# A change to a kernel

A Trainium2 kernel in Tile. Each change is traced through the code before it is run; then its result is given, and at the end why.

## The inputs

From the reference program:

~~~python
D_MODEL = 1024
BATCH = 1
SEQ = 256
DEPTH = 1
HG_HEADS = 4
HG_HEAD_K = 128
HG_HEAD_V = 128
HG_KEY = HG_HEADS * HG_HEAD_K
HG_VAL = HG_HEADS * HG_HEAD_V
GLA_HEADS = 4
GLA_HEAD_K = 64
GLA_HEAD_V = 128
GLA_KEY = GLA_HEADS * GLA_HEAD_K
GLA_VAL = GLA_HEADS * GLA_HEAD_V
GLA_GATE_RANK = 16
GLA_GATE_NORMALIZER = 16.0
MIX_WIDTH = HG_VAL + GLA_VAL
IN_SPLITS = (HG_KEY, HG_KEY, HG_VAL, HG_VAL, GLA_KEY, GLA_KEY, GLA_VAL, GLA_GATE_RANK, GLA_VAL)
IN_WIDTH = sum(IN_SPLITS)
CHUNK = 64
PEER_HEADS = 8
PEER_N_KEYS = 128
PEER_N_EXPERTS = PEER_N_KEYS * PEER_N_KEYS
PEER_QUERY_DIM = 256
PEER_HALF = PEER_QUERY_DIM // 2
PEER_TOPK = 16
PEER_BLOCK = 128
EPS = 1e-6
N_BRANCH = 4
BRANCH_W = D_MODEL // 2
DN_HEADS = 4
DN_DK = BRANCH_W // DN_HEADS
DN_DV = BRANCH_W // DN_HEADS
DN_CHUNK = 64
CONV_W = 4
GM_GROUPS = 4
GM_CH = BRANCH_W // GM_GROUPS
GM_CHUNK = 128
SW_HEADS = 8
SW_KV_HEADS = 2
SW_HD = BRANCH_W // SW_HEADS
SW_WINDOW = 128
SW_BLOCK = 128
MEM_LEN = 256
def setup_inputs(seed=0):
    out = dict(first_inputs(seed))
    for name, value in second_inputs(seed + 1).items():
        if name != "x":
            out[name + "_2"] = value
    return out
def setup_inputs(seed=0):
    import zlib
    import numpy as np
    out = dict(_drawn_inputs(seed))
    spreads = {}
    factors = {'hg_lower_logits': 4.292,
     'hg_norm_g': 3.03,
     'gla_norm_g': 2.877,
     'norm_mem_2': 6.334,
     'sinks_2': 120.897,
     'dn_norm_2': 4.532,
     'gm_norm_2': 8.0,
     'spatial_b_2': 5.462,
     'norm2_g': 2.878}
    for name, (base, spread) in spreads.items():
        noise = np.random.default_rng([zlib.crc32(name.encode()), seed]).standard_normal(out[name].shape)
        drawn = base * np.exp(spread * noise) if base else spread * noise
        out[name] = __import__('jax').numpy.asarray(drawn.astype(out[name].dtype))
    for name, factor in factors.items():
        out[name] = (out[name] * factor).astype(out[name].dtype)
    return out
~~~

## The kernel

This version passes the check below. Parts that the changes do not touch are left out, as marked.

~~~python
from contextlib import ExitStack
import numpy as np
import concourse.bass as bass
import concourse.tile as tile
from concourse import mybir
from concourse._compat import with_exitstack
F32 = mybir.dt.float32
F32R = mybir.dt.float32r
BF = mybir.dt.bfloat16
I32 = mybir.dt.int32
U32 = mybir.dt.uint32
AF = mybir.ActivationFunctionType
OP = mybir.AluOpType
AX = mybir.AxisListType
PSUM = bass.MemoryType.PSUM
P = 128
T = 256
NB = T // P
D = 1024
# ... lines 20 to 28 stand in the diff
LEVELS = (1, 2, 4, 8, 16, 32, 64)
C_N1, C_NP, C_NM, C_BG, C_HG, C_CW, C_SB = 0, 8, 16, 24, 26, 34, 82
C_END = 86
# ... lines 32 to 41 stand in the diff
    live = list(gens)
    while live:
        for g in list(live):
            try:
                next(g)
            except StopIteration:
                live.remove(g)
def weave(main, fill, rate):
    due, more, i = 0.0, True, 0
    for waits in main:
        if waits is True:
            next(fill)
            yield
            continue
        due += rate(i) if callable(rate) else rate
        i += 1
        while more and due >= 1.0:
            due -= 1.0
            try:
                next(fill)
            except StopIteration:
                more = False
        yield
    yield from fill
def pace(main, step, fills, gap):
    now, wake = 0.0, {f: 0.0 for f in fills}
    def go(f):
        try:
            r = next(f)
            wake[f] = now + (gap if r is None else step if r is True else r)
        except StopIteration:
            del wake[f]
    for waits in main:
        if waits is not True:
# ... lines 76 to 80 left out
    while wake:
        now = max(now, min(wake.values()))
        go(min(wake, key=wake.get))
def until(d, *keys):
    for _ in range(10000):
        if all(k in d for k in keys):
            return
        yield True
    raise KeyError(keys)
def chain(*gens):
    for g in gens:
        yield from g
@with_exitstack
def kernel_body(ctx, tc, I, out, dbg=None):
    nc = tc.nc
    dbg = dbg or {}
    V, S, G, TE = nc.vector, nc.scalar, nc.gpsimd, nc.tensor
    cpool = ctx.enter_context(tc.tile_pool(name="consts", bufs=1))
    big = ctx.enter_context(tc.tile_pool(name="big", bufs=N_SLOT))
# ... lines 100 to 112 stand in the diff
    raw, parts = {}, {}
    state = {"next": 0, "cut": 0, "depth": 8, "ahead": N_PAIR - 2, "share": 2}
    def is_split(i):
# ... lines 116 to 118 left out
    def load_to(n, queue=nc.sync):
        while state["next"] < min(n, 4 * G_END):
            i = state["next"]
            raw[i] = slot(f"w{i}")
            queue.dma_start(out=raw[i], in_=I["wts"][4 * STREAM[i // 4] + i % 4])
            state["next"] += 1
    def cut(x, hi, lo, eng=None):
        S.copy(hi, x)
        (eng or V).tensor_tensor(out=lo, in0=x, in1=hi.bitcast(F32), op=OP.subtract)
    def cut_to(n, eng=None):
        for i in range(state["cut"], min(n, state["next"])):
            if is_split(i):
                if i // 4 in (Z_GV, G_O2 + 1):
                    hi, lo = slot(f"wh{i}", F32R), slot(f"wl{i}", F32R)
                else:
                    wp = pair(f"wp{i}", F32R)
                    hi, lo = wp[:, :1024], wp[:, 1024:]
                cut(raw[i], hi, lo, eng or (G if state["pool"] and i % state["share"] == 0 else V))
                parts[i] = chunks(hi), chunks(lo)
        state["cut"] = max(state["cut"], min(n, state["next"]))
    def wt(g, c):
        i = 4 * g + c // 2
        load_to(i + 1 + state["depth"])
        cut_to(i + 1 + state["ahead"])
# ... lines 143 to 147 left out
    xr = [slot(f"x{b}") for b in range(NB)]
    mats = cpool.tile([P, 4, P], F32, name="mats")
    ident, tri, low, up = [mats[:, i] for i in range(4)]
    chan = cpool.tile([P, C_END], F32, name="chan")
    lvl = cpool.tile([P, 7, P], F32, name="lvl")
    w_low = slot("w_low")
    w_glow, w_gup = w_low[:, :KC * 16].rearrange("p (c n) -> p c n", c=KC), w_low[:16, 512:768]
    rows = cpool.tile([P, R_END], F32, name="rows")
    nc.sync.dma_start(out=xr[0], in_=xv[:, 0])
    nc.sync.dma_start(out=mats, in_=I["mats"])
    nc.sync.dma_start(out=xr[1], in_=xv[:, 1])
    nc.sync.dma_start(out=chan, in_=I["chan"])
    load_to(4)
    nc.sync.dma_start(out=w_glow, in_=I["w_glow"].rearrange("p (c n) -> p c n", c=KC))
    nc.sync.dma_start(out=w_gup, in_=I["gla_w_gate_up"][0])
    load_to(6)
    nc.sync.dma_start(out=rows, in_=I["rows"][:, :R_END].to_broadcast([P, R_END]))
    load_to(8)
    nc.sync.dma_start(out=lvl, in_=I["lvl"])
    def row(i, name, queue=S):
        t = slot(name)
        queue.dma_start(out=t, in_=I["gains"][i:i + 1].to_broadcast([P, D]))
# ... lines 170 to 177 left out
    G.iota(iota16, pattern=[[1, 16]], base=0, channel_multiplier=0, allow_small_or_imprecise_dtypes=True)
    def bank(name, tag="pj"):
        return psum.tile([P, 512], F32, tag=tag, name=name)
    def bank4(name, tag="ps"):
        return bank(name, tag).rearrange("p (a b) -> p a b", b=P)
    def small(name, *shape, dt=F32, bufs=2):
        return work.tile([P, *shape], dt, tag=name, name=name, bufs=bufs)
    def rstd(ss, n, scale, name, eps=EPS):
        t = small(f"rsa{n}", n)
        V.tensor_scalar(t, ss, scale, eps, op0=OP.mult, op1=OP.add)
        r = small(f"rsb{n}", n)
        if state["pool"]:
            G.tensor_tensor(out=r, in0=t, in1=mhalf.to_broadcast([P, n]), op=OP.pow)
            return r
        ri, u = r.bitcast(I32), small(f"rsc{n}", n)
        V.tensor_single_scalar(ri, t.bitcast(I32), 1, op=OP.logical_shift_right)
        V.tensor_scalar(ri, ri, -1.0, float(0x5F3759DF), op0=OP.mult, op1=OP.add)
        for _ in range(3):
            V.scalar_tensor_tensor(u, r, -0.5, r, op0=OP.mult, op1=OP.mult)
# ... lines 197 to 203 stand in the diff
        S.activation(j[:, :width], x, AF.Square, accum_out=ss)
        return rstd(ss, 1, 1.0 / width, name)
    def rstd2(ss):
        t = small("rst2", 2)
        V.tensor_scalar(t[:, 0:1], ss[:, 0:1], ss[:, 1:2], EPS, op0=OP.add, op1=OP.add)
        G.tensor_tensor(out=t[:, 1:2], in0=t[:, 0:1], in1=mhalf, op=OP.pow)
        return t[:, 1:2]
    def halves_rstd(x, junk, adds, meanwhile=lambda: None):
        ss = small("ssh", 2)
        for nh in range(2):
            s = slice(nh * 512, (nh + 1) * 512)
            adds[nh](s)
            S.activation(junk[:, s], x[:, s], AF.Square, scale=D ** -0.5, accum_out=ss[:, nh:nh + 1])
# ... lines 217 to 219 left out
    def transposed(x, put, n=KC, scale=None):
        for h in range(n // 4):
            pt = bank4("pt")
            for c in range(4):
                cc = 4 * h + c
                if scale is None:
# ... lines 226 to 231 stand in the diff
    def put_into(dst):
        def put(h, pt):
            o = dst[:, 4 * h:4 * h + 4]
# ... lines 235 to 239 left out
    def gained(o, pt, gain, h):
        V.tensor_tensor(out=o, in0=pt, in1=gain[:, 4 * h:4 * h + 4, None].to_broadcast([P, 4, P]), op=OP.mult)
    def mm3(ps, first, second, start, stop):
        (fh, fl), (sh, sl) = first, second
        TE.matmul(ps, fh, sh, start=start, stop=False)
        TE.matmul(ps, fh, sl, start=False, stop=False)
        TE.matmul(ps, fl, sh, start=False, stop=stop)
    def proj_tok(g, xT, name, n=KC, c0=0, w0=0):
        ps = bank(name)
        for c in range(n):
            x = xT(c0 + c)
            if isinstance(x, tuple):
# ... lines 252 to 257 stand in the diff
    def proj_chan(ps, g, cb, xT):
        s = slice(cb * P, (cb + 1) * P)
        for c in range(KC):
            x = xT(c)
            if isinstance(x, tuple):
# ... lines 263 to 268 stand in the diff
        V.tensor_scalar(xs, x, r, None, op0=OP.mult)
# ... lines 270 to 280 stand in the diff
                for c in range(4):
                    S.activation(t[:, c], pt[:, c], AF.Copy, scale=chan[:, C_N1 + 4 * h + c:C_N1 + 4 * h + c + 1])
            cut(t, xh[h][:, :, tb], xl[h][:, :, tb])
        xs = scaled(xr[b], f"n1{b}")
# ... lines 285 to 288 left out
    def xT_of(b):
        def f(c):
            return tuple(t[c // 4][:, c % 4, b * P:(b + 1) * P] for t in (xh, xl))
        return f
# ... lines 293 to 297 left out
    def bounds():
        V.tensor_tensor(out=lb[:, 0], in0=l0, in1=l1, op=OP.max)
        V.tensor_tensor(out=lb[:, 1], in0=l0, in1=lb[:, 0], op=OP.subtract)
        V.tensor_tensor(out=lb[:, 2], in0=l1, in1=lb[:, 0], op=OP.subtract)
        S.activation(lb[:, 1:3], lb[:, 1:3], AF.Exp)
        V.tensor_tensor(out=lb[:, 3], in0=lb[:, 1], in1=lb[:, 2], op=OP.add)
        V.reciprocal(lb[:, 4], lb[:, 3])
        V.tensor_tensor(out=fb, in0=lb[:, 2], in1=lb[:, 4], op=OP.mult)
        V.tensor_scalar(fb, fb, 0.5, None, op0=OP.mult)
        V.tensor_tensor(out=fa, in0=lb[:, 1], in1=lb[:, 4], op=OP.mult)
# ... lines 308 to 316 stand in the diff
        ps = bank(name)
        for j in range(2):
            proj_chan(ps[:, j * T:(j + 1) * T], g, 2 * hh + j, xT_all)
        return ps
    def by_block(ap, b):
        return ap.rearrange("p (j b t) -> p j b t", j=2, b=NB)[:, :, b]
    def front_chan():
        two = psum.tile([P, 2, 512], F32, tag="acc", bufs=1, name="hf")
        pss = [bank("hf"), bank("hf"), two[:, 0], two[:, 1]]
        for c in range(KC):
            for cb in range(4):
                mm3(pss[cb][:, :T], [w[:, cb * P:(cb + 1) * P] for w in wt2(G_IN, c)], xT_all(c), c == 0, c == KC - 1)
        for h in range(4):
            th = small("th", 512)[:, :T]
            S.activation(th, pss[h][:, :T], AF.Tanh, scale=0.5)
            for b in range(NB):
                t = th[:, b * P:(b + 1) * P]
                V.tensor_scalar(f1[b][:, h], t, fb[:, h:h + 1], fa[:, h:h + 1], op0=OP.mult, op1=OP.add)
                V.tensor_scalar(k1[b][:, h], t, nfb[:, h:h + 1], fb[:, h:h + 1], op0=OP.mult, op1=OP.add)
        yield
        state["ahead"] = N_PAIR - 2
        ps = bank("glow")
        for c in range(KC):
            mm3(ps[:16, :T], [w[:, c] for w in gls], xT_all(c), c == 0, c == KC - 1)
        glow = slot("glow")[:16, :T]
        V.tensor_copy(glow, ps[:16, :T])
        for hh in range(2):
            ps = chan_pair(G_IN + 1, hh, "hq")
            th = small("th", 512)
            S.activation(th, ps, AF.Tanh, scale=0.5)
            ph = slot("ph")[:, :512]
            S.activation(ph, ps, AF.Copy, scale=0.5)
            for b in range(NB):
                V.scalar_tensor_tensor(q1[b][:, 2 * hh:2 * hh + 2], by_block(th, b), 1.0, by_block(ph, b),
                                       op0=OP.add, op1=OP.mult)
            if hh == 0:
# ... lines 353 to 355 left out
                za, zm = small("th", 512), slot("zm")[:, :512]
                for j in range(2):
# ... lines 358 to 360 left out
                    V.tensor_scalar(zm[:, s], pz[:, s], bg, 0.0, op0=OP.add, op1=OP.min)
                S.activation(za, za, AF.Exp, scale=-1.0)
                S.activation(za, za, AF.Ln, bias=one)
                V.tensor_tensor(out=zm, in0=zm, in1=za, op=OP.subtract)
                for b in range(NB):
                    S.activation(f1[b][:, 4:6], by_block(zm, b), AF.Exp, scale=1.0 / 16.0)
            yield
        ps = chan_pair(G_IN + 2, 0, "gq")
        for b in range(NB):
            S.activation(q1[b][:, 4:6], by_block(ps, b), AF.Copy, scale=64.0 ** -0.5)
        yield
        ps = chan_pair(G_IN + 2, 1, "gk")
        for b in range(NB):
            S.copy(k1[b][:, 4:6], by_block(ps, b))
        yield
    def gate_tok(dst, ps, gain):
        th = small("th", 512)
        S.activation(th, ps, AF.Tanh, scale=0.5)
        V.scalar_tensor_tensor(th, th, 1.0, ps, op0=OP.add, op1=OP.mult)
        V.tensor_tensor(out=dst, in0=th.rearrange("p (h d) -> p h d", h=4),
                        in1=gain[:, None, :].to_broadcast([P, 4, P]), op=OP.mult)
    def front_both(g, put):
        ps = [bank("vg") for _ in range(NB)]
        for c in range(KC):
            w = wt2(g, c)
            for b in range(NB):
                mm3(ps[b], xT_of(b)(c), w, c == 0, c == KC - 1)
            yield
        for b in range(NB):
            put(b, ps[b])
        yield
    def front_v(half):
# ... lines 393 to 401 stand in the diff
        return (h, 0, P) if h < 4 else (4 + (h - 4) // 2, 64 * (h % 2), 64 * (h % 2) + 64)
    def halves(t, m):
        v = t.rearrange("p a (n two m) -> p a n two m", two=2, m=m)
        return v[:, :, :, 0], v[:, :, :, 1]
# ... lines 406 to 414 stand in the diff
        fill.memset(kl, 0.0)
        todo = []
        def scores(level, kt, qt):
            m = LEVELS[level - 1] if level else 0
            for i0, hs in ((0, (0, 1, 2, 3)), (4, (4, 6)), (6, (5, 7))):
                ps = bank4("lv")
                n = len(hs)
                ps, o = ps[:, :n], sc[:, i0:i0 + n]
# ... lines 423 to 428 left out
                for j, h in enumerate(hs):
                    t, p0, p1 = head_rows(h)
# ... lines 431 to 436 stand in the diff
                    V.copy_predicated(o, m.bitcast(I32), ps)
                else:
# ... lines 439 to 442 left out
        for m in LEVELS:
            sh = [P, 6, P // (2 * m), m]
            (p0, p1), (s0, _) = halves(pfx, m), halves(sfx, m)
            V.tensor_tensor(out=halves(ql, m)[1], in0=halves(q, m)[1], in1=p1, op=OP.mult)
            if m > 1:
                V.tensor_tensor(out=halves(kl, m)[0], in0=halves(k, m)[0], in1=s0, op=OP.mult)
# ... lines 449 to 451 left out
            for _ in range(lag):
                yield
            scores(1 + LEVELS.index(m), kl if m > 1 else k, ql)
# ... lines 455 to 458 left out
        if b + 1 < NB:
            V.tensor_tensor(out=kl, in0=k, in1=sfx, op=OP.mult)
        if b:
            V.tensor_tensor(out=ql, in0=q, in1=pfx, op=OP.mult)
# ... lines 463 to 469 stand in the diff
                TE.transpose(pt[:, t - g0], kl[:, t], ident)
            S.copy(ql[:, g0:g1], pt[:, :g1 - g0])
        yield
        for g in range(2):
            pt = bank4("st_p")
            for hh in range(4):
                t, p0, p1 = head_rows(4 * g + hh)
                TE.matmul(pt[p0:p1, hh], ql[:, t, p0:p1], v1[b][:, 4 * g + hh], start=True, stop=True)
# ... lines 478 to 481 left out
                    p0 = 64 * (hh % 2)
                    S.copy(s1[p0:p0 + 64, 4 + hh], pt[p0:p0 + 64, hh])
# ... lines 484 to 490 stand in the diff
            po = bank4("o1")
            pos.append(po)
            for hh in range(4):
                h = 4 * g + hh
# ... lines 495 to 500 stand in the diff
        for g, po in enumerate(pos):
            sq = small("th", 512).rearrange("p (a b) -> p a b", a=4)
            S.activation(sq, po, AF.Square)
            V.tensor_reduce(out=ss[:, 4 * g:4 * g + 4], in_=sq, axis=AX.X, op=OP.add)
            if b == 0:
                rs.append(rstd(ss[:, 4 * g:4 * g + 4], 4, 1.0 / P, "on"))
                if g == 0:
                    V.tensor_tensor(out=mixes[g], in0=po, in1=og[b][:, 0:4], op=OP.mult)
        if b:
            r8 = rstd(ss, 8, 1.0 / P, "on")
            rs = r8[:, 0:4], r8[:, 4:8]
        for g, (m, r) in enumerate(zip(mixes, rs)):
            if b or g:
# ... lines 514 to 526 stand in the diff
                if nh == 0:
# ... lines 528 to 534 stand in the diff
    gw = [cpool.tile([P, 8, 16], F32, name=f"gw{b}") for b in range(NB)]
    act = cpool.tile([P, 8, 16], F32, name="act")
    hn, hnT, rowt, score = {}, {}, {}, {}
# ... lines 538 to 543 left out
    def peer_norm(b):
        if b:
            hn[b] = slot(f"hn{b}")
            r = row_rstd(xr[b], D, "n2", hn[b])
            V.scalar_tensor_tensor(hn[b], xr[b], r, rowt["n2"], op0=OP.mult, op1=OP.mult)
        else:
            r = rstd2(score["ss"])
            for s in (slice(0, 512), slice(512, D)):
                V.scalar_tensor_tensor(hn[b][:, s], xr[b][:, s], r, rowt["n2"][:, s], op0=OP.mult, op1=OP.mult)
        hnT[b] = slot3(f"hnT{b}", 8)
        yield
        yield from transposed(hn[b], put_into(hnT[b]))
# ... lines 556 to 559 left out
        V.max(out=vals[:, o], in_=src)
        V.max_index(idxs[:, o], vals[:, o], src)
    def peer_scores(b, h):
        if b and (b, h // 4) not in score:
            score[b, h // 4] = slot3(f"score{h // 4}", 8)
# ... lines 565 to 571 stand in the diff
        yield
        psc = bank4("psc")
        for j in range(2):
            k = 2 * h + j
            TE.matmul(psc[:, j], qT[:, j], rowt["sk"][k // 8][:, k % 8], start=True, stop=True)
        s = score[b, h // 4][:, 2 * (h % 4):2 * (h % 4) + 2] if b else small("sc2", 2, P)
        S.copy(s, psc[:, :2])
        score[b, "of", h] = s[:, 0], s[:, 1]
        yield
    def first_scores():
        ps = [bank("pq"), bank("pq")]
        qT = [small("qT", 2, P)[:, j] for j in range(2)]
        for j in range(2):
            proj_chan(ps[j][:, :P], G_Q, j, lambda c: hnT[0][:, c])
# ... lines 586 to 589 left out
        score[0, "of", 0] = psc
    routed = {}
    def peer_select(b, h):
        yield from until(score, (b, "of", h))
        s = score[b, "of", h]
# ... lines 595 to 599 left out
        cand = small("cand", 16, 16, bufs=1)
        best, pos = small("best", 16), small("pos", 16, dt=U32)
        V.tensor_tensor(out=cand, in0=tv[:, 0, :, None].to_broadcast([P, 16, 16]),
                        in1=tv[:, 1, None, :].to_broadcast([P, 16, 16]), op=OP.add)
        flat = cand.rearrange("p a b -> p (a b)")
        tif = small("tif", 2, 16, dt=BF)
        def places(c0, c1):
# ... lines 607 to 613 left out
            oh = small("oh", 2, 16, 16, bufs=1, dt=BF)[:, :, :n]
# ... lines 615 to 617 left out
            V.tensor_reduce(out=sel, in_=oh, axis=AX.X, op=OP.add)
            V.scalar_tensor_tensor(idx[b][:, h, c], sel[:, 0], 128.0, sel[:, 1], op0=OP.mult, op1=OP.add)
        top8(flat, best, pos, 0)
        V.tensor_copy(tif, ti)
        first = (b, h) == (0, 0)
        if first:
# ... lines 624 to 627 left out
        S.activation(nm, best[:, 0:1], AF.Copy, scale=-1.0)
        S.activation(ex, best, AF.Exp, bias=nm, accum_out=es)
        places(8 if first else 0, 16)
        routed[b, h] = True
        yield
        V.reciprocal(es, es)
        V.tensor_scalar(gw[b][:, h], ex, es, None, op0=OP.mult)
        routed[b, h, "w"] = True
        yield
    def gather(b, h, s):
        t = pair("uv")
        G.indirect_dma_start(out=t, out_offset=None, in_=I["peer_uv"],
# ... lines 640 to 692 stand in the diff
            V.tensor_tensor(out=x[:, s], in0=x[:, s], in1=a.rearrange("p a n -> p (a n)")[:, s], op=OP.add)
        def scale(s):
            V.scalar_tensor_tensor(x[:, s], x[:, s], r, nf[:, s], op0=OP.mult, op1=OP.mult)
        r = halves_rstd(x, junk, (add, add))
        cut_to(4 * Z_GV + 1, G)
        yield
        r2 = halves_rstd(x, junk, (scale, scale), lambda: cut_to(4 * Z_GV + 2, V))
        dump("x2", x, lambda d: d[b * P:(b + 1) * P])
        dr = small("dg", P, bufs=3)
        V.tensor_scalar(dr, ident, r2, None, op0=OP.mult)
        cut_to(4 * Z_GV + 4, G)
# ... lines 704 to 710 left out
        yield from transposed(x, put, scale=dr)
    def peer_out(b):
        V.tensor_tensor(out=xr[b], in0=xr[b], in1=acc[b].rearrange("p a n -> p (a n)"), op=OP.add)
        r = row_rstd(xr[b], D, "nf")
        yield
        V.scalar_tensor_tensor(xr[b], xr[b], r, rowt["nf"], op0=OP.mult, op1=OP.mult)
        dump("x2", xr[b], lambda d: d[b * P:(b + 1) * P])
        yield
    mk, mv = {}, {}
    def memory():
        memT = []
        for b in range(NB):
            t = slot(f"mem{b}")
# ... lines 724 to 731 left out
        for b in range(NB):
            ps = bank("mk")
            for j in range(4):
                proj_chan(ps[:, j * P:(j + 1) * P], G_MEM, j, lambda c: memT[b][:, c])
# ... lines 736 to 738 left out
        for b in range(NB):
            ps = yield from proj_tok(G_MEM + 1, lambda c: memT[b][:, c], "mv")
# ... lines 741 to 794 left out
        ps = bank("swk")
# ... lines 796 to 809 left out
        ps = bank(name)
# ... lines 811 to 835 left out
        V.tensor_tensor(out=z, in0=ba[:, 4:8], in1=rows[:, R_DT:R_DT + 4], op=OP.add)
        V.scalar_tensor_tensor(g, z, -1.0, z, op0=OP.mult, op1=OP.min)
        S.activation(g, g, AF.Exp)
        S.activation(g, g, AF.Ln, bias=one)
# ... lines 840 to 843 left out
        V.scalar_tensor_tensor(g, z, 0.0, g, op0=OP.max, op1=OP.add)
        V.scalar_tensor_tensor(g, g, -1.0, nea, op0=OP.mult, op1=OP.mult)
        V.tensor_scalar(beta, beta, 0.5, 0.5, op0=OP.mult, op1=OP.add)
        yield
        ps = bank4("gc")
# ... lines 849 to 855 left out
        V.tensor_tensor(out=ekd, in0=ps[:, 0, 4:8], in1=gc, op=OP.subtract)
        S.activation(egc, gc, AF.Exp)
        S.activation(ekd, ekd, AF.Exp)
        V.tensor_scalar(hb, beta, 0.5, None, op0=OP.mult)
# ... lines 860 to 865 left out
        S.activation(dL, dL, AF.Exp, scale=-1.0)
        yield
        V.scalar_tensor_tensor(nbe, beta, -1.0, egc, op0=OP.mult, op1=OP.mult)
        V.tensor_tensor(out=dT, in0=dT, in1=tri[:, None, :].to_broadcast([P, 4, P]), op=OP.mult)
        V.tensor_tensor(out=dL, in0=dL, in1=low[:, None, :].to_broadcast([P, 4, P]), op=OP.mult)
        return beta, egc, ekd, nbe, hb, dT, dL
    st = {}
    def deltanet(b):
# ... lines 874 to 880 left out
        ps = bank4("l2p")
# ... lines 882 to 906 left out
        pq = bank4("kq")
# ... lines 908 to 910 left out
        V.tensor_tensor(out=dT, in0=pq, in1=dT, op=OP.mult)
# ... lines 912 to 921 left out
        V.tensor_tensor(out=X[:, 4:8], in0=idb, in1=Lm, op=OP.subtract)
# ... lines 923 to 991 left out
        V.tensor_reduce(out=ss, in_=o[:, 4:8], axis=AX.X, op=OP.add)
# ... lines 993 to 1019 left out
            V.tensor_tensor(out=y, in0=y, in1=B2[z, "of", b], op=OP.mult)
# ... lines 1021 to 1026 left out
        yield from transposed(y, put, n=4)
# ... lines 1028 to 1044 left out
        ps = bank4("sp")
# ... lines 1046 to 1054 left out
    def sliding(b):
        yield from until(B2, ("swq", b))
        q = B2["swq", b]
        sc = slot3("sws", 8)
# ... lines 1059 to 1075 left out
        V.tensor_reduce(out=m, in_=sc, axis=AX.X, op=OP.max)
        V.scalar_tensor_tensor(m, m, sc_, sk, op0=OP.mult, op1=OP.max)
        V.tensor_scalar(nm, m, -1.0, None, op0=OP.mult)
        V.tensor_tensor(out=es, in0=sk, in1=m, op=OP.subtract)
# ... lines 1080 to 1085 left out
        V.tensor_tensor(out=su, in0=su, in1=es, op=OP.add)
# ... lines 1087 to 1111 left out
        V.tensor_tensor(out=y.rearrange("p (h d) -> p h d", h=8), in0=po.rearrange("p (h d) -> p h d", h=8),
                        in1=su[:, :, None].to_broadcast([P, 8, 64]), op=OP.mult)
# ... lines 1114 to 1150 left out
        V.tensor_tensor(out=y.rearrange("p (h d) -> p h d", h=4), in0=po,
                        in1=su[:, :, None].to_broadcast([P, 4, P]), op=OP.mult)
# ... lines 1153 to 1158 left out
        for nh in range(2):
# ... lines 1160 to 1164 left out
    def merge(n):
        order = [(nh, b) for nh in range(2) for b in range(NB)] if n < 3 else [
            (nh, b) for b in range(NB) for nh in range(2)]
        for nh, b in order:
            yield from until(yT, (b, n))
            ps = yield from proj_tok(G_GATE + 3 * n + 2, lambda c: (yT[b, n][0][:, c], yT[b, n][1][:, c]), "up", n=4, w0=4 * nh)
            s = slice(nh * 512, (nh + 1) * 512)
            gt = gates[b, n][:, s]
            if n == 0:
                if nh == 0:
                    mg[b] = slot(f"mg{b}")
                V.scalar_tensor_tensor(mg[b][:, s], gt, 1.0, ps, op0=OP.add, op1=OP.mult)
            else:
                V.scalar_tensor_tensor(gt, gt, 1.0, ps, op0=OP.add, op1=OP.mult)
                V.tensor_tensor(out=mg[b][:, s], in0=mg[b][:, s], in1=gt, op=OP.add)
            yield
    fin = {}
    def finish_T(b):
        fin[b] = slot3(f"mh{b}", 8, P, F32R), slot3(f"ml{b}", 8, P, F32R)
        def put(h, pt):
            hi, lo = [t[:, 4 * h:4 * h + 4] for t in fin[b]]
            S.activation(hi, pt, AF.Copy, scale=0.5)
            V.scalar_tensor_tensor(lo, pt, 0.5, hi.bitcast(F32), op0=OP.mult, op1=OP.subtract)
        yield from transposed(mg[b], put)
    def finish(b):
        mh, ml = fin[b]
        o = slot(f"o{b}")
        ss = small("ssh", 2)
        for nh in range(2):
            ps = yield from proj_tok(G_O2 + nh, lambda c: (mh[:, c], ml[:, c]), "o2")
            S.activation(small("th", 512), ps, AF.Square, scale=D ** -0.5, accum_out=ss[:, nh:nh + 1])
            if nh:
                r = rstd2(ss)
            s = slice(nh * 512, (nh + 1) * 512)
            V.tensor_tensor(out=o[:, s], in0=ps, in1=rowt["np"][:, s], op=OP.mult)
            yield
        for nh in range(2):
            s = slice(nh * 512, (nh + 1) * 512)
            V.scalar_tensor_tensor(o[:, s], o[:, s], r, xr[b][:, s], op0=OP.mult, op1=OP.add)
            nc.sync.dma_start(out=out[0][b * P:(b + 1) * P, s], in_=o[:, s])
        yield
    def both(f, *a, **k):
        for b in range(NB):
            yield from f(*a, b, **k)
    n0, n1 = norm1(0), norm1(1)
    for g, n in ((n0, 0), (n1, 0), (n0, 0), (n1, 1), (n0, 1), (n1, 2), (n0, 3), (n1, 4)):
        next(g, None)
        cut_to(n)
    run(n0, n1)
    bounds()
    state.update(ahead=3, share=3)
    run(front_chan())
# ... lines 1217 to 1232 stand in the diff
    def block2_consts():
        rowt["nf"] = row(1, "row_nf")
        wsm = [slot3(f"wsm{i}", 3, 264) for i in range(3)]
# ... lines 1236 to 1241 left out
        swT = slot3("swT", 4)
        S.dma_start(out=swT, in_=I["swT"].rearrange("p (g t) -> p g t", g=4))
        V.tensor_tensor(out=swT, in0=swT, in1=tri[:, None, :].to_broadcast([P, 4, P]), op=OP.mult)
# ... lines 1245 to 1259 stand in the diff
            yield from peer_scores(1, h)
        yield from step(block2_consts)
        state["depth"] = 4
        yield from memory()
        yield from until(routed, ("out", 0))
        yield from pre2(0)
        yield from small_proj(0)
        yield from qkv(0)
        yield from q_proj(G_SWQ, "swq", 0)
        yield from q_proj(G_XMQ, "xmq", 0)
        state["depth"] = 0
        yield from deltanet(0)
# ... lines 1272 to 1282 stand in the diff
    state["ahead"] = -1
    lo, sp = last_out(1), chain(spatial_u(Z_GU, "gmu", [0]), spatial_u(Z_GV, "gmv", [0]))
    next(lo)
    for _ in range(4):
        next(sp)
    next(lo)
    for _ in range(2):
        next(sp)
    run(lo, sp)
    state.update(depth=4, ahead=3)
    run(spatial_u(Z_GU, "gmu", [1]))
    run(spatial_u(Z_GV, "gmv", [1]))
    def tail_main():
        yield from small_proj(1)
        yield from qkv(1)
        yield from q_proj(G_SWQ, "swq", 1)
        yield from q_proj(G_XMQ, "xmq", 1)
        yield from z_silu(Z_GZ, "zgm")
        yield from z_silu(Z_SW, "zsw")
        yield from z_silu(Z_XM, "zxm")
        yield from z_silu(Z_DN, "zdn", gain=rows[:, R_DN:R_DN + P])
# ... lines 1304 to 1308 left out
        for waits in merge(3):
            yield waits
            i += waits is not True
            if i > 6:
                next(turned, None)
# ... lines 1314 to 1316 left out
        yield from both(branch_T, UP_C, z="zsw")
        yield from memory_attn(1)
        yield from both(branch_T, UP_M, z="zxm")
# ... lines 1320 to 1324 left out
        yield from both(branch_T, UP_A, z="zdn")
    rowt["np"] = row(2, "row_np", nc.sync)
    nc.sync.dma_start(out=rowt["gm"], in_=I["rows"][:, R_GM:R_GM + 512].to_broadcast([P, 512]))
    pace(tail_main(), 1.4, (tail_delta(), tail_spatial(0), tail_spatial(1), tail_rest()), 2.2)
    run(finish(0), finish_T(1))
    run(finish(1))
def pack(inputs):
    a = {k: np.asarray(v) for k, v in inputs.items()}
    f = np.float32
    def tiles(w):
# ... lines 1335 to 1343 left out
    main = np.concatenate([hf, hq, gq, gk, hi, gv, hg, gg], 1)
# ... lines 1345 to 1362 left out
    rows = np.concatenate([a["hg_norm_g"][0], a["gla_norm_g"][0], a["dn_norm_2"][0], a["a_log_2"][0],
# ... lines 1364 to 1396 left out
~~~

## The check

Each version is built for the chip and then run in the instruction-level simulator with its race detector on. The run must end, and the outputs must be finite and agree with the reference within bounds. A version can fail by a data race, a semaphore race, a deadlock, NaN or inf, wrong values, a read of memory that it has not written, or a refusal by the build. The simulator fills memory that was never written with NaN and refuses most reads of bytes that still belong to an earlier tile. Tile gives a tile its slot at its first write; tiles of one tag take their slots in the order in which the code first writes them, while other ready work may be reordered; a deadlock over slots is found when the kernel is built.

## Change 1, to the kernel above

~~~diff
--- before.py
+++ after.py
@@ -20,9 +20,10 @@
 KC = D // P
 EPS = 1e-6
 NEG = -1.0e30
-AHEAD = 3
-LAG = 2
-N_SLOT, N_PAIR = 34, 7
+AHEAD, LAG = (3, 4), (2, 3)
+N_SLOT, N_PAIR = 28, 6
+N_EARLY, N_LATE = 8, 4
+SLOT_US = 2.7
 ZW = 7.0
 SHARE, AH, LAST = 2, 2, 4
 SC_OF = (0, 1, 2, 3, 4, 6, 5, 7)
@@ -32,10 +33,10 @@
 R_HN, R_GN, R_DN, R_AL, R_DT, R_SK = 0, 128, 256, 384, 388, 392
 R_END = R_GM = 400
 M_ID, M_TRI, M_LOW, M_UP = 0, 1, 2, 3
-(G_IN, G_V, G_G, G_OUT, G_Q, G_MEM, G_QKV, G_SWQ, G_XMQ, Z_GU, Z_GV, G_AGAIN, Z_GZ, Z_SW, Z_XM, Z_DN, G_GATE,
- G_O2, G_END) = (0, 3, 5, 7, 9, 13, 15, 18, 19, 20, 21, 22, 27, 28, 29, 30, 31, 43, 45)
+(G_IN, G_V, G_G, G_OUT, G_Q, G_OUT2, G_MEM, G_QKV, G_SWQ, G_XMQ, Z_GU, Z_GV, G_AGAIN, Z_GZ, Z_SW, Z_XM, Z_DN, G_GATE,
+ G_O2, G_END) = (0, 3, 5, 7, 9, 12, 15, 17, 20, 21, 22, 23, 24, 29, 30, 31, 32, 33, 45, 47)
 AGAIN = G_AGAIN - G_QKV
-STREAM = (*range(22), *range(15, 20), *range(22, 40))
+STREAM = (*range(12), 7, 8, *range(12, 22), *range(15, 20), *range(22, 40))
 SPLIT = ((G_IN, G_Q), (Z_GU, G_AGAIN), (Z_GZ, G_END))
 UP_B, UP_C, UP_M, UP_A = 0, 1, 2, 3
 def run(*gens):
@@ -100,13 +101,25 @@
     pairs = ctx.enter_context(tc.tile_pool(name="pairs", bufs=N_PAIR))
     work = ctx.enter_context(tc.tile_pool(name="work", bufs=2))
     psum = ctx.enter_context(tc.tile_pool(name="psum", bufs=3, space=PSUM))
+    first, late = ctx.enter_context(ExitStack()), {}
+    early = first.enter_context(tc.tile_pool(name="early", bufs=N_EARLY))
     ctx.enter_context(tc.manual_schedule())
     def slot(name, dt=F32):
         return big.tile([P, 1024], dt, tag="slot", name=name)
     def slot3(name, n, w=P, dt=F32):
         return slot(name, dt)[:, :n * w].rearrange("p (a b) -> p a b", b=w)
+    def early3(name, n, w=P, dt=F32):
+        t = early.tile([P, 1024], dt, tag="early", name=name)
+        return t[:, :n * w].rearrange("p (a b) -> p a b", b=w)
+    turn = {"at": 0, "ring": N_PAIR}
     def pair(name, dt=F32):
-        return pairs.tile([P, 2048], dt, tag="pair", name=name)
+        k = turn["at"] % turn["ring"]
+        turn["at"] += 1
+        return (pairs if k < N_PAIR else late["pairs"]).tile([P, 2048], dt, tag="pair", name=name)
+    def more_pairs():
+        first.close()
+        late["pairs"] = ctx.enter_context(tc.tile_pool(name="late", bufs=N_LATE))
+        turn.update(at=N_PAIR, ring=N_PAIR + N_LATE)
     def dump(name, ap, view):
         if name in dbg:
             nc.sync.dma_start(out=view(dbg[name]), in_=ap)
@@ -197,7 +210,9 @@
             V.tensor_tensor(out=u, in0=u, in1=t, op=OP.mult)
             V.scalar_tensor_tensor(r, u, 1.5, r, op0=OP.add, op1=OP.mult)
         return r
-    state["pool"] = True
+    state.update(pool=True, pe=0.0)
+    def pe(us):
+        state["pe"] += us
     def row_rstd(x, width, name, junk=None):
         ss = small("ss", 1)
         j = slot(f"{name}_sq") if junk is None else junk
@@ -226,6 +241,7 @@
                     TE.transpose(pt[:, c], x[:, cc * P:(cc + 1) * P], ident)
                 else:
                     TE.matmul(pt[:, c], x[:, cc * P:(cc + 1) * P], scale, start=True, stop=True)
+            pe(1.1)
             yield
             put(h, pt)
         yield
@@ -252,6 +268,7 @@
                 mm3(ps, x, wt2(g, w0 + c), c == 0, c == n - 1)
             else:
                 TE.matmul(ps, x, wt(g, w0 + c), start=c == 0, stop=c == n - 1)
+                pe(0.9)
             if c % 2:
                 yield
         return ps
@@ -263,6 +280,7 @@
                 mm3(ps, [w[:, s] for w in wt2(g, c)], x, c == 0, c == KC - 1)
             else:
                 TE.matmul(ps, wt(g, c)[:, s], x, start=c == 0, stop=c == KC - 1)
+                pe(0.244)
     def scaled(x, name):
         xs = slot(f"{name}_s")
         r = row_rstd(x, D, name, xs)
@@ -270,11 +288,11 @@
         return xs
     xh = [slot3(f"xh{i}", 4, T, F32R) for i in range(2)]
     xl = [slot3(f"xl{i}", 4, T, F32R) for i in range(2)]
+    xT = [early3(f"xT{b}", 8) for b in range(NB)]
     def norm1(b):
         tb = slice(b * P, (b + 1) * P)
-        xT = slot3(f"xT{b}", 8)
         def put(h, pt):
-            t = xT[:, 4 * h:4 * h + 4]
+            t = xT[b][:, 4 * h:4 * h + 4]
             if b == 0:
                 gained(t, pt, chan[:, C_N1:C_N1 + 8], h)
             else:
@@ -308,9 +326,9 @@
         V.tensor_tensor(out=fa, in0=fa, in1=fb, op=OP.add)
         V.tensor_scalar(nfb, fb, -1.0, None, op0=OP.mult)
         cut(w_glow, gls[0], gls[1])
-    q1 = [slot3(f"q1{b}", 6) for b in range(NB)]
-    k1 = [slot3(f"k1{b}", 6) for b in range(NB)]
-    f1 = [slot3(f"f1{b}", 6) for b in range(NB)]
+    q1 = [early3(f"q1{b}", 6) for b in range(NB)]
+    k1 = [early3(f"k1{b}", 6) for b in range(NB)]
+    f1 = [early3(f"f1{b}", 6) for b in range(NB)]
     v1 = [slot3(f"v1{b}", 8) for b in range(NB)]
     og = [slot3(f"og{b}", 8) for b in range(NB)]
     def chan_pair(g, hh, name):
@@ -393,9 +411,11 @@
         def put(b, ps):
             S.copy(v1[b][:, 4 * half:4 * half + 4], ps.rearrange("p (h d) -> p h d", h=4))
         yield from front_both(G_V + half, put)
-    def front_gate(half):
-        gain = rows[:, (R_HN, R_GN)[half]:(R_HN, R_GN)[half] + P]
-        yield from front_both(G_G + half, lambda b, ps: gate_tok(og[b][:, 4 * half:4 * half + 4], ps, gain))
+    def front_gate(b):
+        for half in range(2):
+            ps = yield from proj_tok(G_G + half, (lambda c: xT[b][:, c]) if b else xT_of(b), "g")
+            gate_tok(og[b][:, 4 * half:4 * half + 4], ps, rows[:, (R_HN, R_GN)[half]:(R_HN, R_GN)[half] + P])
+            yield
     s1 = slot3("s1", 8)
     G.memset(s1[:, 4:8], 0.0)
     def head_rows(h):
@@ -406,9 +426,8 @@
     mx = {}
     def mixer_levels(b, lag):
         q, k, pfx = q1[b], k1[b], f1[b]
-        sc = slot3("sc", 8)
-        sfx = slot3("sfx", 6)
-        ql, kl = slot3("ql", 6), slot3("kl", 6)
+        new = early3 if b else slot3
+        sc, sfx, ql, kl = new("sc", 8), new("sfx", 6), new("ql", 6), early3("kl", 6)
         fill = G if b == 0 else V
         fill.memset(sfx, 1.0)
         fill.memset(ql, 0.0)
@@ -431,6 +450,7 @@
                     q_ = halves(qt[p0:p1, t:t + 1], m)[1][:, 0] if m else qt[p0:p1, t]
                     TE.matmul(ps[:, j], kt[p0:p1, t], q_, start=True, stop=True)
                 todo.append((level, o, mask, ps))
+            pe(1.6)
         def place():
             for level, o, m, ps in todo:
                 if level:
@@ -463,7 +483,7 @@
         mx[b] = sc, ql, kl
         yield
     def mixer_state(b):
-        _, ql, kl = mx[b]
+        kl, ql = mx[b][2], early3("kT", 6)
         for g0, g1 in ((0, 4), (4, 6)):
             pt = bank4("kst_p")
             for t in range(g0, g1):
@@ -484,7 +504,7 @@
         yield
     def mixer_out(b):
         sc, ql, _ = mx[b]
-        mix = slot("mix")
+        mix = slot("mix") if b else early.tile([P, 1024], F32, tag="early", name="mix")
         ss = small("ss8", 8)
         pos = []
         for g in range(2):
@@ -495,6 +515,10 @@
                 TE.matmul(po[:, hh], sc[:, SC_OF[h]], v1[b][:, h], start=True, stop=not b)
                 if b:
                     TE.matmul(po[:, hh], ql[:, head_rows(h)[0]], s1[:, h], start=False, stop=True)
+                    pe(0.5)
+        if b:
+            more_pairs()
+            state["late"] = 1
         yield
         mixes = [mix[:, 512 * g:512 * g + 512].rearrange("p (a b) -> p a b", a=4) for g in range(2)]
         rs = []
@@ -514,13 +538,13 @@
                 V.tensor_tensor(out=m, in0=pos[g], in1=og[b][:, 4 * g:4 * g + 4], op=OP.mult)
             V.tensor_tensor(out=m, in0=m, in1=r[:, :, None].to_broadcast([P, 4, P]), op=OP.mult)
         yield
-        mixT = slot3("mixT", 8) if b else (slot3("mixh", 8, P, F32R), slot3("mixl", 8, P, F32R))
+        mixT = slot3("mixT", 8) if b else (early3("mixh", 8, P, F32R), early3("mixl", 8, P, F32R))
         yield
         def put(h, pt):
             cut(pt, *[t[:, 4 * h:4 * h + 4] for t in mixT])
         yield from transposed(mix, put_into(mixT) if b else put)
         for nh in range(2):
-            ps = yield from proj_tok(G_OUT + nh, lambda c: mixT[:, c] if b else tuple(t[:, c] for t in mixT), "wo")
+            ps = yield from proj_tok((G_OUT2 if b else G_OUT) + nh, lambda c: mixT[:, c] if b else tuple(t[:, c] for t in mixT), "wo")
             o = xr[b][:, nh * 512:(nh + 1) * 512]
             V.tensor_tensor(out=o, in0=ps, in1=o, op=OP.add)
             if b == 0:
@@ -528,7 +552,7 @@
                     hn[b], score["ss"] = slot("hn0"), small("ssh", 2)
                 S.activation(hn[b][:, nh * 512:(nh + 1) * 512], o, AF.Square, scale=D ** -0.5,
                              accum_out=score["ss"][:, nh:nh + 1])
-                load_to(4 * G_Q + 4 + 2 * nh)
+                load_to(4 * G_Q + 2 + 2 * nh)
             yield
         dump("h1", xr[b], lambda d: d[b * P:(b + 1) * P])
     idx = [cpool.tile([P, 8, 16], I32, name=f"idx{b}") for b in range(NB)]
@@ -565,7 +589,7 @@
         pq = bank("pq")
         for j in range(2):
             g, cb = divmod(2 * h + j, 4)
-            proj_chan(pq[:, j * P:(j + 1) * P], G_Q + g, cb, lambda c: hnT[b][:, c])
+            proj_chan(pq[:, j * P:(j + 1) * P], G_Q + g + 2 * (g > 2), cb, lambda c: hnT[b][:, c])
             yield
         qT = small("qT", 2, P)
         S.copy(qT, pq[:, :2 * P].rearrange("p (j t) -> p j t", j=2))
@@ -640,53 +664,78 @@
                              in_offset=bass.IndirectOffsetOnAxis(ap=idx[b][:, h, s:s + 1], axis=0))
         return t
     acc = {}
+    all_slots = [(b, h, s) for b in range(NB) for h in range(8) for s in range(16)]
+    def on_dve(b, h, s):
+        if b and h == 0 and s < 2 or b == NB - 1 and h == 7 and s >= 8:
+            return s % 2 == 0 or h == 0
+        return s % 5 == 4
     def peer():
-        slots = [(b, h, s) for b in range(NB) for h in range(8) for s in range(16)]
-        n = len(slots)
-        tiles, wv = {}, {}
-        for i in range(n + AHEAD + LAG):
-            state["left"] = 2 * (n + AHEAD + LAG - i)
+        n = len(all_slots)
+        on_pe = [[x for x in all_slots if x[0] == b and not on_dve(*x)] for b in range(NB)]
+        tiles, wv, dg = {}, {}, {}
+        dots = diags = sums = 0
+        for i in range(n + AHEAD[1] + LAG[1]):
+            ahead, lag = AHEAD[state["late"]], LAG[state["late"]]
+            state["left"] = n + ahead + lag - i
             if i < n:
-                yield from until(routed, slots[i][:2])
-                tiles[i] = gather(*slots[i])
-            yield
-            j = i - AHEAD
-            if 0 <= j < n:
-                b, h, s = slots[j]
-                t = tiles[j][:, :D]
+                yield from until(routed, all_slots[i][:2])
+                tiles[i] = gather(*all_slots[i])
+            while dots < min(n, i - ahead + 1):
+                b, h, s = all_slots[dots]
+                t = tiles[dots][:, :D]
                 V.scalar_tensor_tensor(t, t, 1.0, hn[b], op0=OP.mult, op1=OP.mult,
                                        accum_out=act[:, h, s:s + 1])
                 yield from until(routed, (b, h, "w"))
-                ge = small("ge", 1)
-                wv[j] = small("wv", 1, bufs=4)
+                ge, wv[dots] = small("ge", 1), small("wv", 1, bufs=6)
                 S.activation(ge, act[:, h, s:s + 1], AF.Gelu)
-                S.activation(wv[j], ge, AF.Copy, scale=gw[b][:, h, s:s + 1])
-                if not on_dve(*slots[j]):
-                    dg[j] = small("dg", P, bufs=3)
-                    S.activation(dg[j], ident, AF.Copy, scale=wv[j])
-            j -= LAG
-            if j >= 0:
-                b, h, s = slots[j]
-                t = tiles.pop(j)[:, D:]
-                if h == 0 and s == 0:
-                    acc[b] = psum.tile([P, 2, 512], F32, tag="acc", bufs=1, name=f"acc{b}")
-                if on_dve(*slots[j]):
-                    V.scalar_tensor_tensor(xr[b], t, wv[j], xr[b], op0=OP.mult, op1=OP.add)
+                S.activation(wv[dots], ge, AF.Copy, scale=gw[b][:, h, s:s + 1])
+                dots += 1
+            while diags < min(dots, i - ahead - lag + 3):
+                if not on_dve(*all_slots[diags]):
+                    dg[diags] = small("dg", P, bufs=3)
+                    S.activation(dg[diags], ident, AF.Copy, scale=wv[diags])
+                diags += 1
+            while sums < min(diags, i - ahead - lag + 1):
+                b, h, s = x = all_slots[sums]
+                t = tiles.pop(sums)[:, D:]
+                if on_dve(*x):
+                    V.scalar_tensor_tensor(xr[b], t, wv[sums], xr[b], op0=OP.mult, op1=OP.add)
                 else:
+                    if x == on_pe[b][0]:
+                        acc[b] = psum.tile([P, 2, 512], F32, tag="acc", bufs=1, name=f"acc{b}")
                     for nh in range(2):
-                        TE.matmul(acc[b][:, nh], dg[j], t[:, nh * 512:(nh + 1) * 512],
-                                  start=h == 0 and s == 0, stop=h == 7 and s == 15)
+                        TE.matmul(acc[b][:, nh], dg[sums], t[:, nh * 512:(nh + 1) * 512],
+                                  start=x == on_pe[b][0], stop=x == on_pe[b][-1])
+                    pe(1.8)
                 if b == NB - 1 and h == 7 and 8 <= s < 12:
                     load_to(4 * Z_GU + 2 * (s - 7), S)
-                if h == 7 and s == 15 and b + 1 < NB:
-                    run(peer_out(b))
-                    routed["out", b] = True
-                if n <= i < n + 4:
-                    cut_to(4 * Z_GU + 1 + i - n, G if i % 2 else V)
-            yield
-    dg = {}
-    def on_dve(b, h, s):
-        return b == NB - 1 and h == 7 and s >= 8 and s % 2 == 0
+                if b and h == 0 and s == 1:
+                    run(peer_out(b - 1))
+                    routed["out", b - 1] = True
+                sums += 1
+            if n <= i < n + 4:
+                cut_to(4 * Z_GU + 1 + i - n, G if i % 2 else V)
+            yield
+    def gathers(main, routes, rate, others):
+        credit, due, i = 0.0, 0.0, 0
+        for waits in main:
+            if waits is True:
+                if next(routes, True) is True:
+                    next(others)
+                continue
+            due += rate(i)
+            i += 1
+            while due >= 1.0:
+                due -= 1.0
+                next(routes, None)
+            credit = min(credit + SLOT_US, 2 * SLOT_US) - state["pe"]
+            state["pe"] = 0.0
+            while credit > 0 and state["left"] > LAST:
+                if next(others, True) is True:
+                    break
+                credit -= max(state["pe"], 0.6)
+                state["pe"] = 0.0
+        yield from others
     def last_out(b):
         x, junk, a, nf = xr[b], hn[b], acc[b], rowt["nf"]
         def add(s):
@@ -1217,16 +1266,25 @@
     half_gains = rows[:, :R_AL].rearrange("p (a b) -> p a b", b=P)
     V.tensor_scalar(half_gains, half_gains, 0.5, None, op0=OP.mult)
     state.update(depth=7, ahead=3)
-    run(weave(chain(front_v(0), front_v(1), front_gate(0), front_gate(1)), mixer_levels(0, 2), 0.5))
+    run(weave(chain(front_v(0), front_v(1), front_gate(0)), mixer_levels(0, 2), 1.0))
     state["depth"] = 0
     load_to(4 * G_Q + 2)
     load_keys()
-    run(mixer_out(0))
-    load_to(4 * G_Q + 8)
-    run(peer_norm(0))
+    rest = front_gate(1)
+    def after(g, n, k):
+        for h, m in ((g, n), (rest, k)):
+            for _ in range(m):
+                next(h, None)
+    mo, pn = mixer_out(0), peer_norm(0)
+    after(mo, 2, 2)
+    run(mo)
+    load_to(4 * G_Q + 6)
+    after(pn, 1, 2)
+    run(pn)
     first_scores()
     run(peer_select(0, 0), mixer_state(0))
-    state.update(pool=False, ahead=0)
+    load_to(4 * G_Q + 8)
+    state.update(pool=False, ahead=0, depth=2)
     def step(f, *a):
         f(*a)
         yield
@@ -1245,15 +1303,17 @@
         B2["swT"] = swT
     def routes():
         for h in range(1, 8):
-            if h == 4:
-                state["scored"] = True
+            if h >= 6:
+                yield from until(score, "mixed")
             yield from peer_scores(0, h)
             yield from peer_select(0, h)
         for h in range(8):
             yield from peer_select(1, h)
     def shadow():
+        yield from rest
         yield from mixer_levels(1, 1)
         yield from mixer_out(1)
+        score["mixed"] = True
         yield from peer_norm(1)
         for h in range(8):
             yield from until(score, (0, "of", h))
@@ -1272,11 +1332,8 @@
         yield from sliding(0)
         yield from memory_attn(0)
         pre2_cut(0)
-    def rate_routes(i):
-        return 1.0 if i < 11 else 0.31
-    def rate_shadow(i):
-        return 0.0 if state["left"] <= LAST else 1.0 if i < 14 else 0.3 if i < 75 else 0.5 if i < 500 else 1.0
-    run(weave(weave(peer(), routes(), rate_routes), shadow(), rate_shadow))
+    state["late"] = 0
+    run(gathers(peer(), routes(), lambda i: 1.2 if i < 10 else 0.6, shadow()))
     state["pool"] = True
     rowt["gm"] = slot("row_gm")[:, :512]
     state["share"] = SHARE
~~~

### Trace

1. The diff in order.
- Constants: `N_SLOT` 34→28, `N_PAIR` 7→6, new `N_EARLY=8`, `N_LATE=4`; `AHEAD`, `LAG` become pairs.
- Group table and `STREAM`: groups 7, 8 are streamed a second time (`G_OUT2`).
- Pools: `early` (tag "early"), later closed and replaced by `late` (tag "pair"); `pair` picks between `pairs` and `late`.
- `pe()` is Python bookkeeping only.
- `xT`, `q1`, `k1`, `f1`, `kl`, `kT`, block 0's `mix`/`mixh`/`mixl`, and block 1's `sc`/`sfx`/`ql` move to `early`.
- `front_gate` goes per block; block 1 uses plain `xT[1]` and raw weights.
- `mixer_out` calls `more_pairs()` for b=1 and uses `G_OUT2`.
- `peer_scores` skips the two inserted groups.
- `peer` is rewritten: more slots summed on VectorE, `wv` bufs 4→6, `acc` start/stop moved. `gathers` replaces the weaves; routes and shadow are reordered.

2. Stream indices. `STREAM` positions 0..11 are groups 0..11, positions 12, 13 are 7, 8, positions 14..23 are 12..21, 24..28 are 15..19, and 29..46 are 22..39. The length is 47 = `G_END`. G_Q groups sit at 9, 10, 11, 14; `G_Q + g + 2 * (g > 2)` gives 14 for g=3. `G_MEM=15` is group 13 as before, `G_QKV=17` is 15, `Z_GU=22` is 20, `G_GATE=33` is 26, `G_O2=45` is 38. `AGAIN` stays 7. The renumbering is right.

3. Space. Before: 34·4096 + 7·8192 = 196608 bytes. After: 28·4096 + 6·8192 + 8·4096 = 196608. `wv` grows by two small tiles only. `late` is 4·8192 = 32768 bytes, exactly the 8·4096 of `early`, which was the last SBUF pool opened. No growth of note.

4. `early` occupancy. Does the ninth tile find a slot? First writes: `xT0`, `xT1`, and the six of `q1`/`k1`/`f1` make 8. `kl` of block 0 is the ninth. `xT[0]` is read last by `cut(t, ...)` in `norm1`, because `front_gate(0)` uses `xT_of(b)` on `xh`/`xl`; so one slot is free. `mix`, `mixh`, `mixl` come after `mixer_levels(0)` has been drained by `weave`, freeing `q1[0]`, `k1[0]`, `f1[0]`. Live then: `xT1`, three of block 1, `kl`, `mix`, `mixh`, `mixl` = 8. It fits exactly, given slots from a free pool. A strict rotation would want `xT1`'s slot for `mix`, while `rest` still reads it; the allocator takes any free slot, so this closes.

5. `mixer_state(0)`: `kT` with `xT1`, the three of block 1 and `kl` is 5 plus whatever of the mix tiles is not yet released, each of which has its readers earlier in code. Its `ql` is written by `S.copy(ql[:, g0:g1], ...)` for 0..4 and 4..6 before the `st_p` matmuls read all six. `mixer_levels(1)`: `yield from rest` precedes it in `shadow`, so `xT1` is done; 3 + 4 = 7. Fits.

6. Closing `early`. `more_pairs()` stands after the `g` loop, so the last reads of `sc` and `ql` are already issued. After it b=1 uses `slot("mix")` and `slot3("mixT")`. `rest`, the only other reader of `xT[1]`, is exhausted. No access to an `early` tile follows the close. The first writes into `late` are gather DMAs over those bytes; Tile owes the ordering on the released bytes, and the code has no stale handle.

7. Pair counts. With (3, 2): at trip i, sums has reached i−5, so tiles i−5..i live = 6 = `N_PAIR`. With (4, 3): i−7..i = 8 of 10. After the switch `turn["at"]=6`: four gathers go to `late`, the next to `pairs`, where at most three or four old tiles live. Fits. On the change 3→4 the bounds merely drop, and the `while` loops skip trips.

8. `dg` and `wv`. When diag k is written, k ≤ i−ahead−lag+2 and sums are through k−3, so three are live of three. `wv`: dot i−ahead against sums through i−1−ahead−lag gives lag+1 = 4 of 6. Both fit.

9. `acc`. `on_dve(1,0,0)` and `(1,0,1)` are true, so `on_pe[1][0]` is (1,0,2). `peer_out(0)` runs at sum (1,0,1), before `acc[1]` takes the single buffer. `start` falls on the first PE slot and `stop` on the last, (0,7,15) for block 0 since 15 % 5 = 0, and (1,7,15) for block 1 since odd s there is not on DVE. The start bit clears each bank before accumulation, as the Trainium skill's PSUM page asks. VectorE additions into `xr[b]` come after `hn[b]` has been formed from it.

10. Does `peer_out(0)` find `rowt["nf"]`? It is set in `block2_consts`, after eight `peer_scores(1, h)`. The sum occurs near trip 136. Estimated shadow cost up to there is about 100 µs, plus 27 µs for routes, against roughly 1.3 µs of net credit per trip: about trip 100. Also `until(routed, (1, 0))` drives `others` when late. Margin exists but is not large.

11. Waits. `routes` at h ≥ 6 waits on "mixed"; `gathers` then calls `next(others)`, which still has work. `score[0,"of",h]` waits in `shadow` return True and break the inner loop, after which `due` moves `routes`. No cycle.

12. Slots of `big`. `front_gate(1)` now holds eight raw G_G tiles. At load 34 live tiles are at most `xr` 2, `xh`/`xl` 4, `v1` 2, `og0`, `sc`/`sfx`/`ql` 3, `s1`, G_G 8, G_OUT 7 = 28. It fits. Later, 16 G_Q raws + `xr` 2, `hn` 2, `hnT` 2, `n2`, keys about 2, one score = 26, plus two prefetches 28; the second score comes after the first G_Q groups are released. `rest` has about six steps left when `gathers` starts and goes first, so the G_G slots free before routes need many. Tight but closed.

13. PSUM: `rest` holds one "pj" bank across `first_scores`, which takes two: three of three. Operands of block 1's gate are F32 `xT[1]` and F32 raw weights, a legal matmul already used in form for `mixT`. `wt`'s return lines are left out.

14. Weighing: no fault found. The riskiest new access is the gather into `late` over `early` bytes, closed by `more_pairs()` standing after the last reads. Residual risks are a slot deadlock in the 28 slots or in the exactly full `early`, and the schedule margin of step 10. The forecast is a pass.

Verdict before the run: it passes the check (chance of passing: 70 in 100).

### Result

The version passed the check.

## Why change 1 passed

A near version deadlocked:

~~~text
DeadlockException: Deadlock detected!
Tile w59_2701 (needed by I-2702, InstDMACopy from kernel.py::136) is waiting for a slot of tag 'slot' of pool 'big' (bufs=28); all of that tag's slots are held by hn0_1140, hnT0_1186, mixT_2530, row_n2_1045, skT0_1047, skT1_1048, w36_1041, w37_1043, w38_1173, w39_1175, w40_1177, w41_1179, w42_1307, w43_1309, w44_1953, w45_1957, w46_1961, w47_1965, w51_2679, w52_2681, w53_2683, w54_2685, w55_2687, w56_2689, w57_2693, w58_2697, x0_75, x1_76.
[cut]
~~~

From that version to this one:

~~~diff
--- before.py
+++ after.py
@@ -1285,5 +1285,5 @@
     run(peer_select(0, 0), mixer_state(0))
     load_to(4 * G_Q + 8)
-    state.update(pool=False, ahead=0)
+    state.update(pool=False, ahead=0, depth=2)
     def step(f, *a):
         f(*a)
@@ -1304,6 +1304,6 @@
     def routes():
         for h in range(1, 8):
-            if h == 4:
-                state["scored"] = True
+            if h >= 6:
+                yield from until(score, "mixed")
             yield from peer_scores(0, h)
             yield from peer_select(0, h)
@@ -1314,4 +1314,5 @@
         yield from mixer_levels(1, 1)
         yield from mixer_out(1)
+        score["mixed"] = True
         yield from peer_norm(1)
         for h in range(8):
~~~

In the near version the tightest place is the 28-slot `big` pool while block 1's mixer projects through its second copy of the output weights. `STREAM` now puts groups 7 and 8 between the third and fourth query groups, so `G_OUT2` owns w48 to w55 and query heads 6 and 7 own w56 to w59 (`G_Q + g + 2 * (g > 2)`). `load_to` loads strictly in order.

In the near version `routes()` could run head 6 while `mixer_out(1)` was still projecting. With `depth` at 0, only the head 6 or 7 projection itself asks for w59. Reaching it pulled in every earlier weight. The message lists twelve query tiles w36 to w47, eight tiles w51 to w58, and eight others including `mixT`: 28 in all. Slots for w51 to w55 come free only after matmuls of `mixer_out(1)`, which the code writes after the w59 load.

Here `if h >= 6: yield from until(score, "mixed")` holds heads 6 and 7 back until `score["mixed"] = True`, which follows `mixer_out(1)`. `shadow()` reaches that line without waiting on `routes()`, so the gate adds no cycle. The rule, slots taken at first write in code order, comes from the stated check; the message agrees with it. `depth=2` changed too, and no run separates the two edits, but the gate is what addresses the w59 demand.

On a chip. No chip run of this version is shown, and a pass in the simulator leaves that open.

The trace in hindsight. Steps 11 and 12 carried the outcome, but only in part: step 11 shows that the "mixed" wait makes no cycle, without saying what it protects. Step 12 counts 16 query tiles and skips the moment that broke the near version, `mixT` plus `G_OUT2` tiles beside w56 to w59.

Step 5 is false: "`kT` with `xT1`, the three of block 1 and `kl` is 5"; it is 1 + 1 + 3 + 1 = 6, still within 8. Step 9's "clears each bank" is inexact: by the Trainium skill's PSUM page the first matmul of a group clears the bank's written bits, not its data, and then overwrites; the conclusion stands.

Step 4's free-slot choice and step 10's microsecond figures were estimates. The pass settles that both pools' slots sufficed and that `rowt["nf"]` was set in time for this build; step 10's margin remains unmeasured. `wt`'s return lines are left out.

To carry over. When a streamed weight order gains tiles between groups used by two interleaved generators, count the slots held when the faster generator demands the later group, since the in-order loader must first take slots for tiles that the slower one has yet to release.
